# A change to a kernel

A Trainium2 kernel in raw Bass. Each change is traced through the code before it is run; then its result is given, and at the end why.

## The inputs

From the reference program:

~~~python
D_MODEL = 1024
BATCH = 1
SEQ = 1024
DEPTH = 1
GRID_W = 64
CTX_LEN = 256
N_MOD = 6
D_MIX = D_MODEL
D_REC = D_MIX // 2
REC_HEADS = 8
REC_HEAD_DIM = D_REC // REC_HEADS
CONV_W = 4
LRU_C = 8.0
D_POOL = D_MIX // 4
POOL_WINDOWS = (2, 4, 8, 16)
POOL_GROUP = D_POOL // len(POOL_WINDOWS)
D_FOUR = D_MIX - D_REC - D_POOL
FOUR_HEADS = 4
FOUR_HEAD_DIM = D_FOUR // FOUR_HEADS
D_IN = 2 * D_REC + D_POOL + D_FOUR
N_GROUPS = 4
EXPERTS_PER_GROUP = 4
N_EXPERTS = N_GROUPS * EXPERTS_PER_GROUP
TOP_K_EXPERT = 2
D_EXPERT = 512
EPS = 1e-6
kernel_name = 'hybrid_rglru_pool_fourier_hmoe_dit'
~~~

The reference program's inputs, by name, type and shape:

~~~text
x: float32 [1, 1024, 1024]
c: float32 [1, 1024]
ctx: float32 [1, 256, 1024]
c_ctx: float32 [1024]
mod_w: float32 [1, 1024, 6144]
mod_b: float32 [1, 6144]
norm_mix_g: float32 [1, 1024]
norm_ffn_g: float32 [1, 1024]
w_in: float32 [1, 1024, 1536]
conv_w: float32 [1, 4, 512]
conv_b: float32 [1, 512]
rec_gate_a_w: float32 [1, 2, 8, 64, 64]
rec_gate_a_b: float32 [1, 2, 512]
rec_gate_x_w: float32 [1, 2, 8, 64, 64]
rec_gate_x_b: float32 [1, 2, 512]
rec_lambda: float32 [1, 2, 512]
pool_w: float32 [1, 4, 64, 64]
pool_scale: float32 [1, 256]
fourier_w: float32 [1, 4, 64, 64]
w_out: float32 [1, 1024, 1024]
router_group_w: float32 [1, 1024, 4]
router_group_b: float32 [1, 4]
router_expert_w: float32 [1, 1024, 16]
router_expert_b: float32 [1, 16]
expert_w_gate: float32 [1, 16, 1024, 512]
expert_w_up: float32 [1, 16, 1024, 512]
expert_w_down: float32 [1, 16, 512, 1024]
final_norm_g: float32 [1024]
~~~

## The kernel

This version passes the check below. Parts that the changes do not touch are left out, as marked.

~~~python
from contextlib import ExitStack
import numpy as np
import concourse.bass as bass
from concourse import mybir
F32 = mybir.dt.float32
F32R = mybir.dt.float32r
BF16 = mybir.dt.bfloat16
I32 = mybir.dt.int32
ALU = mybir.AluOpType
ACT = mybir.ActivationFunctionType
AX = mybir.AxisListType
P = 128
D = 1024
KD = D // P
SEQ = 1024
NT = SEQ // P
CTX = 256
NC_ = CTX // P
ROWS, COLS = 16, 64
D_REC, D_POOL, D_FOUR = 512, 256, 256
D_IN = 2 * D_REC + D_POOL + D_FOUR
NI = D_REC // P
TOT = CTX + SEQ
HALF = 512
GRID_PAD = 8
NE, NG, EPG = 16, 4, 4
DE = 512
KE = DE // P
EPS = 1e-6
GELU_C = float(np.sqrt(2.0 / np.pi))
MAXT = SEQ * 2 // P + NE
TAB = MAXT + 2
NFLD = 5
CO = {}
# ... lines 35 to 40 left out
NCONST = _at
PV = {}
# ... lines 43 to 47 left out
NPV = _at
def constants():
    c = np.zeros((P, NCONST), np.float32)
    def put(name, value):
        c[:, CO[name][0]:CO[name][1]] = value
# ... lines 53 to 62 left out
        for half in range(2):
# ... lines 64 to 81 left out
def build(nc, x, c, ctx, c_ctx, mod_w, mod_b, norm_mix_g, norm_ffn_g, w_in, conv_w, conv_b, gate_a_w, gate_a_b,
          gate_x_w, gate_x_b, lam, pool_w, pool_scale, fourier_w, w_out, rg_w, rg_b, re_w, re_b, wg, wu, wd,
          final_g, consts, dft, out):
    xn_d = nc.dram_tensor("normed_rows", [SEQ, D], F32).ap()
    x1_d = nc.dram_tensor("mixed_rows", [SEQ, D], F32).ap()
    y_d = nc.dram_tensor("expert_rows", [MAXT, P, D], F32).ap()
    es = ExitStack()
    with es:
# ... lines 90 to 92 left out
        def at(name, shape, dt, off):
            size = int(np.prod(shape[1:])) * (2 if dt == BF16 else 4)
            assert base + off + size <= end, (name, base + off + size - end)
            free_at[0] = max(free_at[0], off + size)
            return nc.alloc_sbuf_tensor_at(name, list(shape), dt, offset=base + off)
        cursor = [0]
        def keep(name, shape, dt=F32):
            off = cursor[0]
            size = int(np.prod(shape[1:])) * (2 if dt == BF16 else 4)
            cursor[0] += (size + 31) // 32 * 32
            return at(name, shape, dt, off)
        def sem(name):
            return es.enter_context(nc.semaphore(name))
        bank = [es.enter_context(nc.psum_tensor(f"bank{i}", [P, HALF], F32)) for i in range(8)]
# ... lines 107 to 116 left out
        LG = keep("LG", [P, NT, NG + NE])
# ... lines 118 to 121 left out
        PHASE = cursor[0]
        def K(name):
            return cst[:, CO[name][0]:CO[name][1]]
        ident, ones = K("ident"), K("ones")
        def V(name, i=None):
            a, b = PV[name]
            return pv[:, a:b] if i is None else pv[:, a + i:a + i + 1]
        o = PHASE
        hT = at("hT", [P, KD, SEQ], F32, o)
        wout_sb = at("wout_sb", [P, KD, D], F32, o); o += 32768
        yT = at("yT", [P, KD, SEQ], F32, o)
        xt = at("xt", [P, NT, D], F32, o); o += 32768
        hTc = at("hTc", [P, KD, CTX], F32, o)
        scr = at("scr", [P, D], F32, o)
        shr = at("shr", [P, D], F32, o + 4096); o += 8192
        wring = at("wring", [P, 3, KD, P], F32, o); o += 12288
        dring = at("dring", [P, 3, SEQ], F32, o - 12288)
        mring = at("mring", [P, 2, KD, 256], F32, o)
        gff = at("gff", [P, D], F32, o); o += 16384
        macc = at("macc", [P, D], F32, o); o += 4096
        rec0 = o
        RH = [at(f"RH{d}", [P, TOT], F32, o + 5120 * d) for d in range(2)]
        IH = [at(f"IH{d}", [P, TOT], F32, o + 10240 + 5120 * d) for d in range(2)]
        AA = [at(f"AA{d}", [P, TOT], F32, o + 20480 + 5120 * d) for d in range(2)]
        Q = at("Q", [P, TOT], F32, o + 30720); o += 35840
        mrow = at("mrow", [2, 2 * D], F32, rec0)
        U = [at(f"U{d}", [P, TOT], F32, o + 5120 * d) for d in range(2)]; o += 10240
        ZPL = TOT + 6
# ... lines 150 to 169 left out
        NX = 3
# ... lines 171 to 175 left out
        WP = at("WP", [P, KE, 2, 3 * D], F32R, o); o += KE * 2 * 3 * D * 4
        raw = at("raw", [P, KE, 3 * D], F32, o); o += KE * 3 * D * 4
# ... lines 178 to 183 left out
        RK = at("RK", [P, NE, NT], F32, o); o += 512
        rkt = at("rkt", [P, NT], F32, o); o += 32
        RV = at("RV", [P, NE, NT, NFLD], BF16, o); o += 1280
# ... lines 187 to 191 left out
        R_ = {}
# ... lines 193 to 209 left out
        fx = at("fx", [P, NT, D], F32, PHASE + 98304)
# ... lines 211 to 214 left out
        s_mcol = sem("mod_rows_copied")
# ... lines 216 to 218 left out
        s_gb2 = sem("mix_gate_bias_in")
        s_gb5 = sem("ffn_gate_bias_in")
        s_gf = sem("final_gain_in")
        s_bd0 = sem("blockdiag_zeroed")
        s_mod = [sem(f"modw_in{n}") for n in range(4)]
        s_modu = sem("modw_used_by_pe")
        s_modv = sem("modw_used_by_dve")
        s_win = [sem(f"win_in{n}") for n in range(3)]
        s_dft = [sem(f"dft_in{n}") for n in range(3)]
        s_dftu = sem("dft_used")
        s_wout = sem("wout_in")
        s_zero = sem("zero_row")
        s_zero_d = sem("sums_zeroed")
        s_pvp = sem("params_transposed")
        s_pv = sem("params_ready")
        s_sil = sem("silu_tanh")
        s_silu = sem("silu_ready")
# ... lines 236 to 241 left out
        s_z = sem("z_ready")
# ... lines 243 to 249 left out
        s_y = sem("recurrent_done")
# ... lines 251 to 255 left out
        s_py = sem("pool_ready")
        s_csw = sem("csw_product")
        s_cswc = sem("csw_ready")
        s_fc = sem("dft_copied")
        s_fy = sem("fourier_ready")
# ... lines 261 to 289 left out
        s_logu = [sem(f"gate_up_split{j}") for j in range(KE)]
# ... lines 291 to 314 left out
        s_tpa = sem("h_ready_scalar")
        s_tpv = sem("h_ready_vector")
        s_hgu = sem("gate_up_hi")
        s_hdn = sem("down_hi")
        s_pch = sem("prepare_chain")
        s_fg = [sem(f"expert_rows_in{n}") for n in range(NT)]
        s_gb3 = sem("shift_bias_in")
        s_gb4 = sem("scale_bias_in")
        s_gff = sem("ffn_gain_in")
        s_fl = [sem(f"x1_back{n}") for n in range(2)]
        s_fx1 = sem("final_sum")
        s_fs = sem("final_square")
        s_fm = sem("final_mean")
        s_fr = sem("final_root")
        s_fo = sem("final_row")
        s_out = sem("out_stored")
        COLT = [("x", 0), ("g", 0), ("p", 0), ("x", 1), ("g", 1), ("p", 1), ("x", 2), ("g", 2), ("x", 3), ("g", 3),
                ("f", 0), ("f", 1)]
        OFF = {"x": 0, "g": D_REC, "p": 2 * D_REC, "f": 2 * D_REC + D_POOL}
        GATES_AFTER = {("p", 0): 0, ("p", 1): 1, ("g", 2): 2, ("g", 3): 3}
        UNITS = [(ct, part) for ct in COLT for part in ((("c",) if ct[0] == "x" else ()) + (0, 1))]
        UNIT = {u: n for n, u in enumerate(UNITS)}
        GPARTS = [(CTX, HALF), (CTX + HALF, HALF), (0, CTX)]
        GUNITS = [(i, d, g, q) for i in range(NI) for d in range(2) for g in range(2) for q in range(3)]
        NMC = 6 * D // 256
        MORD = (0, 1, 2, 5, 3, 4)
        mod_slot = lambda n: n % 4 if n < 2 * MCH else n % 2
        mod_fill = lambda n: n // 4 + 1 if n < 2 * MCH else 2 * MCH // 4 + (n - 2 * MCH) // 2 + 1
        XPARTS = (range(0, 2), range(2, 6), range(6, 10))
        MCH = D // 256
        block = es.enter_context(nc.Block())
        @block.sync
        def _(sp):
# ... lines 348 to 355 left out
            for name, src in prows:
                sp.dma_start(prow[PV[name][0]:PV[name][1], :], src).then_inc(s_prow, 16)
            xv = x[0].rearrange("(t p) d -> p t d", p=P)
            mv = mod_w[0].rearrange("(k p) n -> p k n", p=P)
            def load_mod(n):
                if 4 <= n < 2 * MCH + 2:
                    sp.wait_ge(s_modu, n - 3)
                if n >= 2 * MCH + 2:
                    sp.wait_ge(s_modv, n - 1 - 2 * MCH)
                a = MORD[n // MCH] * D + n % MCH * 256
                slot = mod_slot(n)
                sp.dma_start(mslot[slot], mv[:, :, a:a + 256]).then_inc(s_mod[slot], 16)
# ... lines 368 to 370 left out
            def load_win(n):
                if n >= 3:
                    sp.wait_ge(s_z, UNIT[(COLT[n - 3], 1)] + 1)
                a = OFF[COLT[n][0]] + COLT[n][1] * P
                sp.dma_start(wring[:, n % 3], wv[:, :, a:a + P]).then_inc(s_win[n % 3], 16)
# ... lines 376 to 392 left out
            sp.dma_start(g2[:], mod_b[0:1, 2 * D:3 * D].partition_broadcast(P).rearrange("p a n -> p (a n)"))\
                .then_inc(s_gb2, 16)
            sp.wait_ge(s_zero, 1)
            for r in range(NE, MAXT):
# ... lines 397 to 399 left out
            for n in range(3, len(COLT)):
# ... lines 401 to 403 left out
                        load_mod(mod_next)
                        mod_next += 1
                if n == 5:
                    sp.wait_ge(s_zero_d, 16 * (MAXT - NE))
                    sp.dma_start(g5[:], everywhere(mod_b[0:1, 5 * D:6 * D])).then_inc(s_gb5, 16)
            sp.dma_start(shr[:], everywhere(mod_b[0:1, 3 * D:4 * D])).then_inc(s_gb3, 16)
            sp.dma_start(scr[:], everywhere(mod_b[0:1, 4 * D:5 * D])).then_inc(s_gb4, 16)
            load_mod(NMC - 2)
            load_mod(NMC - 1)
            sp.wait_ge(s_z, len(UNITS))
            for k in range(NT):
                if k >= 3:
                    sp.wait_ge(s_dftu, k - 2)
                sp.dma_start(dring[:, k % 3], dft[k * P:(k + 1) * P, :]).then_inc(s_dft[k % 3], 16)
                if k == 2:
                    sp.wait_ge(s_modv, 4 * MCH)
                    sp.dma_start(gff[:], everywhere(norm_ffn_g[0:1])).then_inc(s_gff, 16)
            for half in range(2):
                sp.dma_start(wout_sb[:, 4 * half:4 * half + 4],
                             w_out[0].rearrange("(k p) n -> p k n", p=P)[:, 4 * half:4 * half + 4]).then_inc(s_wout, 16)
            sp.wait_ge(s_y, NI)
            for t in range(NX):
                sp.dma_start(xr[t][:], xv[:, t]).then_inc(s_xr[t], 16)
            x1v = x1_d.rearrange("(t p) d -> p t d", p=P)
            xnv = xn_d.rearrange("(t p) d -> p t d", p=P)
            for t in range(NT):
                sp.wait_ge(s_x1, t + 1)
                sp.dma_start(x1v[:, t], xr[t % NX][:]).then_inc(s_x1d[t % NX], 16)
                sp.wait_ge(s_xn, t + 1)
                sp.dma_start(xnv[:, t], xs[t % 2][:]).then_inc(s_xnd[t % 2], 16)
# ... lines 434 to 436 left out
            def load_gate_up(e, j):
                for g, w in enumerate((wg, wu)):
                    a = w[0, e] if isinstance(e, int) else w[0, e].rearrange("a k n -> (a k) n")
                    sp.dma_start(raw[:, j, g * D:(g + 1) * D].rearrange("p (k n) -> p k n", n=HALF),
                                 a[2 * P * j:2 * P * (j + 1), :].rearrange("(k p) n -> p k n", p=P)).then_inc(s_rgu[j], 16)
            def load_down(e, j):
                a = wd[0, e] if isinstance(e, int) else wd[0, e].rearrange("a h n -> (a h) n")
                sp.dma_start(raw[:, j, 2 * D:], a[j * P:(j + 1) * P, :]).then_inc(s_rdn[j], 16)
            sp.wait_ge(s_lg, NT)
            for n in range(NX):
# ... lines 447 to 454 left out
            with sp.Fori(1, NE) as e:
                for j in range(KE):
                    sp.wait_ge(s_logu[j], e)
                    load_gate_up(bass.ds(e, 1), j)
                for j in range(KE):
                    sp.wait_ge(s_lod[j], e)
                    load_down(bass.ds(e, 1), j)
            for j in range(KE):
                sp.wait_ge(s_logu[j], NE)
                sp.wait_ge(s_lod[j], NE)
            for h in range(2):
                sp.dma_start(fx[:, 4 * h:4 * h + 4], x1v[:, 4 * h:4 * h + 4]).then_inc(s_fl[h], 16)
            sp.dma_start(gfin[:], final_g.partition_broadcast(P)).then_inc(s_gf, 16)
            ov = out[0].rearrange("(t p) d -> p t d", p=P)
            for t in range(NT):
                sp.wait_ge(s_fo, t + 1)
                sp.dma_start(ov[:, t], fb[t][:]).then_inc(s_out, 16)
            sp.wait_ge(s_out, 16 * NT)
        @block.gpsimd
        def _(pool):
# ... lines 475 to 484 left out
            def link(ins):
                chain[0] += 1
                ins.then_inc(s_pc, 1)
                pool.wait_ge(s_pc, chain[0])
            def add(o_, a_, b_):
                return pool.tensor_tensor(o_, a_, b_, ALU.add)
            for m in range(2):
# ... lines 492 to 520 left out
                link(pool.tensor_tensor(C0[:, :, 0:COLS], C0[:, :, 0:COLS], icc.to_broadcast([P, ROWS, COLS]),
                                        ALU.mult))
                pool.tensor_tensor(z, C0[:, :, 0:COLS], z, ALU.subtract).then_inc(s_pd, 1)
            def hold(n):
                pool.wait_ge(s_held, n + 1)
                pool.tensor_tensor(held[:], held[:], held[:], ALU.mult).then_inc(s_held, 1)
            def split_down(e1, j):
                pool.wait_ge(s_hdn, 4 * e1 + j + 1)
                pool.tensor_tensor(WP[:, j, 1, 2 * D:], raw[:, j, 2 * D:], WP[:, j, 0, 2 * D:].bitcast(F32),
                                   ALU.subtract).then_inc(s_lod[j], 1)
            def gather(q):
                pool.wait_ge(s_ids, q + 1)
                if not isinstance(q, int):
                    hold(q - 2)
                pool.indirect_dma_start(out=xg[:], out_offset=None, in_=xn_d,
                                        in_offset=bass.IndirectOffsetOnAxis(ap=idg[:, 0:1], axis=0)).then_inc(s_xg, 16)
            for n in range(2):
                pool.wait_ge(s_xnd[n], 16 * (NT // 2))
            gather(0)
            pool.wait_ge(s_xgt, 2)
            gather(1)
            for j in range(KE):
                split_down(0, j)
            W = pool.value_load(tab[0:1, 3, 0:1], min_val=NE, max_val=MAXT)
            with pool.Fori(0, MAXT // 2) as it:
                with pool.If(2 * it < W):
                    for par in range(2):
                        s = 2 * it + par
                        L = pool.value_load(tab[0:1, 2, bass.ds(s, 1)], min_val=0, max_val=1)
# ... lines 550 to 568 left out
        def _(pe):
# ... lines 570 to 620 left out
            def gates(i):
                pe.wait_ge(s_conv, i + 1)
                for d in range(2):
                    for g in range(2):
                        for q, (a, w) in enumerate(GPARTS):
                            n = GUNITS.index((i, d, g, q))
                            if n >= 3:
                                pe.wait_ge(s_gu, n - 2)
                            pe.matmul(bank[4 + n % 3][:, 0:w], bdg[:, 2 * d + g, i, :], U[i % 2][:, a:a + w],
                                      start=True, stop=True).then_inc(s_g, 1)
            def mod_product(m, h):
                i = MORD.index(m) - 2
                pe.wait_ge(s_macc, i + 1)
                if i + h:
                    pe.wait_ge(s_mrow, 2 * i + h)
                pe.matmul(bank[7][:], ones, macc[:, h * HALF:(h + 1) * HALF], start=True,
                          stop=True).then_inc(s_m25, 1)
            MOD_AFTER = {3: [(2, 0)], 4: [(2, 1)], 6: [(5, 0)], 7: [(5, 1)], 8: [(3, 0)], 9: [(3, 1)],
# ... lines 639 to 646 left out
            NU = len(UNITS)
            pe.wait_ge(s_zu, NU)
            pe.wait_ge(s_pd, 2)
            for i in range(NT):
                u = NU + i
                pe.wait_ge(s_zu, u - 3)
                for m, zf in enumerate((zf0, zf1)):
                    mm = pe.matmul(bank[u % 4][:, m * 256:(m + 1) * 256], zf[:, i * P:(i + 1) * P], csw[:, m, :],
                                   start=True, stop=True)
                mm.then_inc(s_z, 1)
            pe.wait_ge(s_mrow, 8)
            pe.wait_ge(s_gu, len(GUNITS))
            for m in range(2):
                for h in range(2):
                    q = 2 * m + h
                    if q >= 2:
                        pe.wait_ge(s_py, q - 1)
                    pe.matmul(bank[6 + q % 2][:], wpb[:, m, :], yT[:, 4 + m, h * HALF:(h + 1) * HALF], start=True,
                              stop=True).then_inc(s_pm, 1)
            pe.wait_ge(s_zu, NU + NT)
            for k in range(NT):
                pe.wait_ge(s_dft[k % 3], 16 * (k // 3 + 1))
                for m in range(2):
                    pe.matmul(bank[4 + m][:, 0:1], Vf[:, k, m, 0:P], K("alt"), start=k == 0, stop=k == NT - 1)
                    pe.matmul(bank[m][:], Vf[:, k, m, 0:P], dring[:, k % 3, 0:HALF], start=k == 0, stop=k == NT - 1)
                    mm = pe.matmul(bank[2 + m][:], Vf[:, k, m, P:2 * P], dring[:, k % 3, HALF:], start=k == 0,
                                   stop=k == NT - 1)
                mm.then_inc(s_dftu, 1)
            pe.wait_ge(s_wout, 32)
            pe.wait_ge(s_y, NI)
            pe.wait_ge(s_py, 4)
            pe.wait_ge(s_fy, 2)
            def out_proj(t):
                for h in range(2):
                    u = 2 * t + h
                    if u >= 4:
                        pe.wait_ge(s_mixu, u - 3)
                    for k in range(KD):
                        mm = pe.matmul(bank[u % 4][:], yT[:, k, t * P:(t + 1) * P],
                                       wout_sb[:, k, h * HALF:(h + 1) * HALF], start=k == 0, stop=k == KD - 1)
                    mm.then_inc(s_mix, 1)
            def turn(t):
                pe.wait_ge(s_xn, t + 1)
                if t >= 1:
                    pe.wait_ge(s_h2, t)
                for k in range(KD):
                    mm = pe.transpose(bank[4 + k // 4][:, (k % 4) * P:(k % 4 + 1) * P], xs[t % 2][:, k * P:(k + 1) * P],
                                      ident)
                mm.then_inc(s_t2, 1)
            def logits(t):
                pe.wait_ge(s_h2, t + 1)
                if t >= 1:
                    pe.wait_ge(s_lg, t)
                for k in range(KD):
                    mm = pe.matmul(bank[6][:, 0:NG + NE], h2[:, k, :], rw[:, k, :], start=k == 0, stop=k == KD - 1)
                mm.then_inc(s_lgp, 1)
# ... lines 703 to 719 left out
            mm.then_inc(s_rk, 1)
            def slot_numbers(q, E1, first=False):
                pe.wait_ge(s_oh, q + 1)
                if not first or q:
                    pe.wait_ge(s_idf, q)
                for i in range(NT):
                    mm = pe.matmul(bank[2][:, 0:NFLD], oh[:, i, :],
                                   RV[:, E1, i, :] if isinstance(E1, int) else
                                   RV[:, bass.ds(E1, 1), i, :].rearrange("p a n -> p (a n)"),
                                   start=i == 0, stop=i == NT - 1)
                mm.then_inc(s_idx, 1)
            def turn_rows(q, r):
                if r == 0:
                    pe.wait_ge(s_xg, 16 * q + 16)
                for k in range(4):
                    kk = 4 * r + k
                    mm = pe.transpose(bank[(3, 6)[r]][:, k * P:(k + 1) * P], xg[:, kk * P:(kk + 1) * P], ident)
                mm.then_inc(s_xgt, 1)
# ... lines 738 to 751 left out
            def turn_hidden(s, h):
                pe.wait_ge(s_hid, 2 * s + h + 1)
                for j in range(2 * h, 2 * h + 2):
                    mm = pe.transpose(bank[(7, 0)[h]][:, j * P:(j + 1) * P], sg[:, j * P:(j + 1) * P], ident)
                mm.then_inc(s_hT, 1)
# ... lines 757 to 771 left out
            W = pe.value_load(tab[0:1, 3, 0:1], min_val=NE, max_val=MAXT)
# ... lines 773 to 775 left out
            with pe.Fori(0, MAXT // 2) as it:
                with pe.If(2 * it < W):
                    for par in range(2):
                        s = 2 * it + par
                        E = pe.value_load(tab[0:1, 0, bass.ds(s, 1)], min_val=0, max_val=NE - 1)
# ... lines 781 to 794 left out
        def _(act):
            A_ = act.activation
# ... lines 797 to 801 left out
            act.wait_ge(s_lam, 1)
            A_(lamw[:, 1], lamw[:, 0], ACT.Exp, scale=-1.0).then_inc(s_lame, 1)
            for b, tiles in enumerate(XPARTS):
                if b < 2:
                    act.wait_ge(s_modu, 2 * b + 2)
                    act.dma_start(xt[:, 4 * b:4 * b + 4], xv[:, 4 * b:4 * b + 4]).then_inc(s_x[b + 1], 16)
                act.wait_ge(s_x[b], 16)
                for t in tiles:
                    src = ctxt[:, t] if t < NC_ else xt[:, t - NC_]
                    if t >= 2:
                        act.wait_ge(s_ss, t - 1)
                    A_(AA[t % 2][:, 0:D], src, ACT.Square, accum_out=stat[:, t:t + 1]).then_inc(s_ss, 1)
                act.wait_ge(s_ms, b + 1)
                cols = stat[:, tiles[0]:tiles[-1] + 1]
                A_(cols, cols, ACT.Sqrt).then_inc(s_sq, 1)
            for b in range(4):
                act.wait_ge(s_modu, 2 * b + 2)
                A_(mrow[:, b * HALF:(b + 1) * HALF], bank[b][0:2, :], ACT.Copy).then_inc(s_mcol, 1)
            def h_unit(n):
                part = n // KD
                k = n % KD
                g = 1 if part == 0 else 0
                dst = hTc[:, k, :] if part == 0 else hT[:, k, (part - 1) * HALF:part * HALF]
                return k, g, dst, bank[n % 4][:, 0:CTX if part == 0 else HALF]
            act.wait_ge(s_scsh, 1)
            for n in range(0, 3 * KD, 2):
                k, g, dst, src = h_unit(n)
                act.wait_ge(s_tpe, n + 1)
                A_(dst, src, ACT.Identity, scale=sc_mix[:, k, g:g + 1], bias=sh_mix[:, k, g:g + 1]).then_inc(s_tpa, 1)
            act.wait_ge(s_csw, 1)
            A_(csw[:].rearrange("p m n -> p (m n)"), bank[7][:], ACT.Copy).then_inc(s_cswc, 1)
            def take_x(i):
                if i == 0:
# ... lines 835 to 837 left out
                if i >= 2:
                    act.wait_ge(s_y, i - 1)
                for part in ("c", 0, 1):
                    u = UNIT[(("x", i), part)]
                    act.wait_ge(s_z, u + 1)
                    w = CTX if part == "c" else HALF
                    zo = 2 if part == "c" else CTX + 5 + part * HALF
# ... lines 845 to 848 left out
            def take_g(i):
                if i >= 2:
                    act.wait_ge(s_y, i - 1)
                if i >= 1:
                    act.wait_ge(s_gel, i)
                for part in (0, 1):
                    u = UNIT[(("g", i), part)]
                    act.wait_ge(s_z, u + 1)
                    A_(gz[i % 2][:, part * HALF:(part + 1) * HALF], bank[u % 4][:], ACT.Copy)
                    A_(gt[:, part * HALF:(part + 1) * HALF], bank[u % 4][:], ACT.Square).then_inc(s_zu, 1)
            def gelu_tanh(i):
                act.wait_ge(s_gp, i + 1)
                A_(gt[:], gt[:], ACT.Tanh, scale=GELU_C).then_inc(s_gth, 1)
            def take_p(m):
                for part in (0, 1):
                    u = UNIT[(("p", m), part)]
                    act.wait_ge(s_z, u + 1)
                    A_(yT[:, 4 + m, part * HALF:(part + 1) * HALF], bank[u % 4][:], ACT.Copy).then_inc(s_zu, 1)
            def take_f(m):
                if m == 0:
                    act.wait_ge(s_m25, 8)
                else:
                    act.wait_ge(s_conv, NI)
                for part in (0, 1):
                    u = UNIT[(("f", m), part)]
                    act.wait_ge(s_z, u + 1)
                    A_((zf0, zf1)[m][:, part * HALF:(part + 1) * HALF], bank[u % 4][:], ACT.Copy).then_inc(s_zu, 1)
# ... lines 876 to 892 left out
            def rec_root(i):
                for d in range(2):
                    act.wait_ge(s_rm, 2 * i + d + 1)
                    A_(RH[d][:], RH[d][:], ACT.Sqrt, scale=0.25).then_inc(s_rr, 1)
# ... lines 897 to 920 left out
            NU = len(UNITS)
            for i in range(NT):
                act.wait_ge(s_z, NU + i + 1)
                A_(Vf[:, i].rearrange("p m n -> p (m n)"), bank[(NU + i) % 4][:], ACT.Copy).then_inc(s_zu, 1)
            for q in range(4):
                m, h = q // 2, q % 2
                act.wait_ge(s_pm, q + 1)
                A_(yT[:, 4 + m, h * HALF:(h + 1) * HALF], bank[6 + q % 2][:], ACT.Copy, scale=V("psc", m)).then_inc(s_py, 1)
            act.wait_ge(s_dftu, NT)
            act.wait_ge(s_y, NI)
            for m in range(2):
                A_((gt, Q)[m][:, 0:HALF], bank[m][:], ACT.Copy).then_inc(s_fc, 1)
            for t in range(NT):
                act.wait_ge(s_x1, t + 1)
                A_(xm[t % 2][:], xr[t % NX][:], ACT.Square, accum_out=stat[:, 10 + t:11 + t]).then_inc(s_ss2, 1)
                act.wait_ge(s_ms2, t + 1)
                A_(stat[:, 18 + t:19 + t], stat[:, 10 + t:11 + t], ACT.Sqrt).then_inc(s_rt2, 1)
                act.wait_ge(s_t2, t + 1)
                if t >= 1:
# ... lines 940 to 947 left out
            def hi_gate_up(e1, j):
                act.wait_ge(s_rgu[j], 32 * e1 + 32)
                A_(WP[:, j, 0, 0:2 * D], raw[:, j, 0:2 * D], ACT.Copy).then_inc(s_hgu, 1)
            def hi_down(e1, j):
                act.wait_ge(s_rdn[j], 16 * e1 + 16)
                A_(WP[:, j, 0, 2 * D:], raw[:, j, 2 * D:], ACT.Copy).then_inc(s_hdn, 1)
            def hi_rows(q, p2, r):
                act.wait_ge(s_xgt, 2 * q + r + 1)
                A_(xp[:, p2, 0, 4 * r:4 * r + 4, :], bank[(3, 6)[r]][:].rearrange("p (k n) -> p k n", n=P),
                   ACT.Copy).then_inc(s_xgh, 1)
            for n in range(2):
                act.sem_inc(s_ys[n], 16)
# ... lines 960 to 966 left out
            W = act.value_load(tab[0:1, 3, 0:1], min_val=NE, max_val=MAXT)
            with act.Fori(0, MAXT // 2) as it:
                with act.If(2 * it < W):
                    for par in range(2):
                        s = 2 * it + par
                        L = act.value_load(tab[0:1, 2, bass.ds(s, 1)], min_val=0, max_val=1)
# ... lines 973 to 1003 left out
        def _(dve):
            chain = [0]
            def link(ins):
                chain[0] += 1
                ins.then_inc(s_dv, 1)
                dve.wait_ge(s_dv, chain[0])
# ... lines 1010 to 1063 left out
            def conv(i):
                dve.wait_ge(s_zu, UNIT[(("x", i), 1)] + 1)
                for a, b, w in ((0, 0, CTX), (CTX, CTX + 3, SEQ)):
                    u = U[i % 2][:, a:a + w]
                    for tap in (0, 1, 3):
                        ins = stt(out=u, in0=zpad[:, b + tap:b + tap + w], scalar=V("convw", tap * NI + i), in1=u,
                                  op0=ALU.mult, op1=ALU.add)
                        if tap != 3:
                            link(ins)
                ins.then_inc(s_conv, 1)
            def gelu_poly(i):
                dve.wait_ge(s_zu, UNIT[(("g", i), 1)] + 1)
                link(ts(gt[:], gt[:], 0.044715, 1.0, ALU.mult, ALU.add))
                tt(gt[:], gt[:], gz[i % 2][:], ALU.mult).then_inc(s_gp, 1)
            def gelu_end(i):
                dve.wait_ge(s_gth, i + 1)
                stt(out=gz[i % 2][:], in0=gt[:], scalar=1.0, in1=gz[i % 2][:], op0=ALU.add,
                    op1=ALU.mult).then_inc(s_gel, 1)
            def rec_input(i):
                for d in range(2):
                    dve.wait_ge(s_ra, 2 * i + d + 1)
                    stt(out=IH[d][:], in0=IH[d][:], scalar=1.0, in1=U[i % 2][:], op0=ALU.add, op1=ALU.mult)
                    if d:
                        dve.wait_ge(s_rm, 2 * i + 1)
                    link(tt(Q[:], AA[d][:], AA[d][:], ALU.mult))
                    stt(out=RH[d][:], in0=Q[:], scalar=1.0, in1=RH[d][:], op0=ALU.add, op1=ALU.mult).then_inc(s_rm, 1)
            def rec_scan(i):
                for d in range(2):
                    dve.wait_ge(s_rr, 2 * i + d + 1)
                    link(tt(IH[d][:], IH[d][:], RH[d][:], ALU.mult))
                    if d == 0:
                        link(dve.tensor_tensor_scan(RH[0][:], AA[0][:], IH[0][:], 0.0, ALU.mult, ALU.add))
                    else:
                        r = lambda b_, lo, hi: b_[:, lo:hi][:, ::-1]
                        link(dve.tensor_tensor_scan(r(RH[1], 0, CTX), r(AA[1], 0, CTX), r(IH[1], 0, CTX), 0.0,
                                                    ALU.mult, ALU.add))
                        link(dve.tensor_tensor_scan(r(RH[1], CTX, TOT), r(AA[1], CTX, TOT), r(IH[1], CTX, TOT),
                                                    RH[1][:, 0:1], ALU.mult, ALU.add))
                link(tt(RH[0][:, CTX:], RH[0][:, CTX:], RH[1][:, CTX:], ALU.add))
                stt(out=yT[:, i, :], in0=gz[i % 2][:], scalar=0.5, in1=RH[0][:, CTX:], op0=ALU.mult,
                    op1=ALU.mult).then_inc(s_y, 1)
            def mod_sums(m):
                for q in range(MCH):
                    n = MORD.index(m) * MCH + q
                    dve.wait_ge(s_mod[mod_slot(n)], 16 * mod_fill(n))
                    dst = macc[:, q * 256:(q + 1) * 256]
                    for k in range(KD):
                        ck = silu_c[:, 0, k:k + 1]
                        if k == 0:
                            link(ts(dst, mring[:, n % 2, k, :], ck, None, ALU.mult))
                        else:
                            ins = stt(out=dst, in0=mring[:, n % 2, k, :], scalar=ck, in1=dst, op0=ALU.mult,
                                      op1=ALU.add)
                            if k < KD - 1:
                                link(ins)
                    ins.then_inc(s_modv, 1)
                    dve.wait_ge(s_modv, n + 1 - 2 * MCH)
                dve.memset(stat[:, 62:63], 0.0).then_inc(s_macc, 1)
            def mod_end(m, h):
                i = MORD.index(m) - 2
                g = {2: g2, 5: g5, 3: shr, 4: scr}[m]
                dve.wait_ge({2: s_gb2, 5: s_gb5, 3: s_gb3, 4: s_gb4}[m], 16)
                dve.wait_ge(s_m25, 2 * i + h + 1)
                tt(g[:, h * HALF:(h + 1) * HALF], g[:, h * HALF:(h + 1) * HALF], bank[7][:], ALU.add).then_inc(s_mrow, 1)
                if (m, h) == (4, 1):
                    dve.wait_ge(s_mrow, 8)
                    dve.wait_ge(s_gff, 16)
                    link(stt(out=scr[:], in0=scr[:], scalar=1.0, in1=gff[:], op0=ALU.add, op1=ALU.mult))
            conv(0)
            gelu_poly(0)
            mod_sums(2)
            gelu_end(0)
            rec_input(0)
            for i, (m, m_next) in enumerate(((2, 5), (5, 3), (3, 4))):
# ... lines 1138 to 1142 left out
                mod_sums(m_next)
                gelu_end(i + 1)
                rec_input(i + 1)
            rec_scan(3)
            mod_end(4, 0)
            mod_end(4, 1)
            for m in range(2):
                dve.wait_ge(s_fc, m + 1)
                cs = (gt, Q)[m]
                tt(yT[:, 6 + m, 0:HALF], cs[:, 0:HALF], bank[2 + m][:], ALU.add)
                tt(yT[:, 6 + m, HALF + 1:SEQ][:, ::-1], cs[:, 1:HALF], bank[2 + m][:, 1:HALF], ALU.subtract)
                dve.tensor_copy(yT[:, 6 + m, HALF:HALF + 1], bank[4 + m][:, 0:1]).then_inc(s_fy, 1)
            for t in range(NT + 1):
                if t < NT:
                    xb, tmp = xr[t % NX], xm[t % 2]
                    dve.wait_ge(s_xr[t % NX], 16 * (t // NX + 1))
                    for h in range(2):
                        dve.wait_ge(s_mix, 2 * t + h + 1)
                        tt(tmp[:, h * HALF:(h + 1) * HALF], bank[(2 * t + h) % 4][:], g2[:, h * HALF:(h + 1) * HALF],
# ... lines 1162 to 1183 left out
            def b4(a):
                return a.unsqueeze(2).to_broadcast([P, NT, 4])
            def first_max(src, mx, hot, key, km):
                link(dve.tensor_reduce(mx, src, AX.X, ALU.max))
                link(tt(key, src, b4(mx), ALU.is_equal))
                link(tt(key, key, f4, ALU.mult))
                link(dve.tensor_reduce(km, key, AX.X, ALU.max))
                link(tt(hot, key, b4(km), ALU.is_equal))
# ... lines 1192 to 1277 left out
            def lo_gate_up(e1, j):
                dve.wait_ge(s_hgu, 4 * e1 + j + 1)
                tt(WP[:, j, 1, 0:2 * D], raw[:, j, 0:2 * D], WP[:, j, 0, 0:2 * D].bitcast(F32),
                   ALU.subtract).then_inc(s_logu[j], 1)
            NLINK = 2
            def plink(q, ins, k):
                ins.then_inc(s_pch, 1)
                dve.wait_ge(s_pch, NLINK * q + k)
            def prepare_slots(q, E1, T1):
                rk1 = RK[:, E1, :] if isinstance(E1, int) else RK[:, bass.ds(E1, 1), :].rearrange("p a n -> p (a n)")
                s0 = K("slot0")[:, 0:1] if isinstance(T1, int) else K("slot0")[:, bass.ds(T1, 1)]
                plink(q, ts(rkt[:], rk1, s0, None, ALU.subtract), 1)
                if not isinstance(q, int) or q:
                    dve.wait_ge(s_idx, q)
                tt(oh[:], K("iota").unsqueeze(1).to_broadcast([P, NT, P]),
                   rkt[:].unsqueeze(2).to_broadcast([P, NT, P]), ALU.is_equal).then_inc(s_oh, 1)
            def slot_ids(q):
                dve.wait_ge(s_idx, q + 1)
                if not isinstance(q, int) or q:
                    dve.wait_ge(s_pch, NLINK * q)
                dve.tensor_copy(idf[:, 0:NFLD], bank[2][:, 0:NFLD]).then_inc(s_idf, 1)
                dve.wait_ge(s_idf, q + 1)
                if not isinstance(q, int) or q:
                    dve.wait_ge(s_xg, 16 * q)
                tt(idg[:], idf[:, 0:1], idf[:, 1:2], ALU.add).then_inc(s_ids, 1)
            def slot_gates(q, p2):
                dve.tensor_reduce(gcol[:, p2], idf[:, 2:5], AX.X, ALU.add).then_inc(s_pch, 1)
            def lo_rows(q, p2, r):
                dve.wait_ge(s_xgh, 2 * q + r + 1)
                tt(xp[:, p2, 1, 4 * r:4 * r + 4, :], bank[(3, 6)[r]][:].rearrange("p (k n) -> p k n", n=P),
                   xp[:, p2, 0, 4 * r:4 * r + 4, :].bitcast(F32), ALU.subtract).then_inc(s_xgr, 1)
            dve.sem_inc(s_ye, 2)
            E1 = dve.value_load(tab[0:1, 0, 1:2], min_val=0, max_val=NE - 1)
            T1 = dve.value_load(tab[0:1, 1, 1:2], min_val=0, max_val=TAB - 1)
            prepare_slots(0, 0, 0)
            slot_ids(0)
            slot_gates(0, 0)
            prepare_slots(1, E1, T1)
            slot_ids(1)
            slot_gates(1, 1)
            for j in range(KE):
                lo_gate_up(0, j)
            for r in range(2):
                lo_rows(0, 0, r)
            W = dve.value_load(tab[0:1, 3, 0:1], min_val=NE, max_val=MAXT)
            with dve.Fori(0, MAXT // 2) as it:
                with dve.If(2 * it < W):
                    for par in range(2):
                        s = 2 * it + par
                        L = dve.value_load(tab[0:1, 2, bass.ds(s, 1)], min_val=0, max_val=1)
                        E1 = dve.value_load(tab[0:1, 0, bass.ds(s + 1, 1)], min_val=0, max_val=NE - 1)
# ... lines 1329 to 1343 left out
                        for h in range(2):
                            dve.wait_ge(s_hfr, 2 * s + h + 1)
                            tt(hp[:, 1, 2 * h:2 * h + 2, :],
                               bank[(7, 0)[h]][:, h * 2 * P:(h + 1) * 2 * P].rearrange("p (k n) -> p k n", n=P),
                               hp[:, 0, 2 * h:2 * h + 2, :].bitcast(F32), ALU.subtract).then_inc(s_hps, 1)
                        for r in range(2):
                            lo_rows(s + 1, 1 - par, r)
# ... lines 1351 to 1356 left out
                        for h in range(2):
                            hs = slice(h * HALF, (h + 1) * HALF)
                            stt(out=ysc[:, par, hs], in0=bank[4 + h][:], scalar=gcol[:, par, 0:1], in1=g5[:, hs],
                                op0=ALU.mult, op1=ALU.mult).then_inc(s_ye, 1)
                        dve.wait_ge(s_ye, 2 * s + 4)
                        slot_gates(s + 2, par)
            for h in range(2):
                dve.wait_ge(s_fl[h], 16)
            dve.wait_ge(s_gf, 16)
            def final_sum(t):
                dve.wait_ge(s_fg[t], 32)
                link(tt(fa[t][:], fa[t][:], fb[t][:], ALU.add))
                tt(fx[:, t], fx[:, t], fa[t][:], ALU.add).then_inc(s_fx1, 1)
            def final_row(t):
                dve.wait_ge(s_fs, t + 1)
                ts(stat[:, 28 + t:29 + t], stat[:, 28 + t:29 + t], 1.0 / D, EPS, ALU.mult, ALU.add).then_inc(s_fm, 1)
                dve.wait_ge(s_fr, t + 1)
                link(dve.reciprocal(stat[:, 36 + t:37 + t], stat[:, 36 + t:37 + t]))
                stt(out=fb[t][:], in0=fx[:, t], scalar=stat[:, 36 + t:37 + t], in1=gfin[:], op0=ALU.mult,
                    op1=ALU.mult).then_inc(s_fo, 1)
# ... lines 1377 to 1381 left out
_INS = ["x", "c", "ctx", "c_ctx", "mod_w", "mod_b", "norm_mix_g", "norm_ffn_g", "w_in", "conv_w", "conv_b",
# ... lines 1383 to 1385 left out
def kernel(**inputs):
# ... lines 1387 to 1391 left out
    for name in _INS + ["consts", "dft"]:
        a = {"consts": packed, "dft": dft}[name] if name in ("consts", "dft") else np.ascontiguousarray(inputs[name])
        arrays[f"in_{name}"] = a
        args.append(nc.dram_tensor(f"in_{name}", a.shape, mybir.dt.from_np(a.dtype), kind="ExternalInput").ap())
    args.append(nc.dram_tensor("result", (1, SEQ, D), F32, kind="ExternalOutput").ap())
# ... lines 1397 to 1400 left out
~~~

## The check

Each version is built for the chip and then run in the instruction-level simulator with its race detector on. The run must end, and the outputs must be finite and agree with the reference within bounds. A version can fail by a data race, a semaphore race, a deadlock, NaN or inf, wrong values, a read of memory that it has not written, or a refusal by the build. The simulator fills memory that was never written with NaN and refuses most reads of bytes that still belong to an earlier tile. The race detector takes semaphore waits and drains, with what follows from them, as order. Queue order serves between TensorE's matmuls and transposes, except in the row-tile case below; on another engine it does not order a compute instruction's write after an earlier compute instruction's read, whatever the distance. It also counts as data races, when nothing orders them, two engines on one PSUM bank and 32-partition quadrant, reads included; two matmuls from different row tiles of one tiling mode into one bank and quadrant; and two Pool instructions in which different Q7 cores both read or both write the same 16 partitions, the cores being counted from each operand's start partition. A wait on an engine's compute instruction covers its earlier compute instructions. Most reads of SBUF or PSUM bytes last written under another tensor's name are refused, padding included.

## Change 1, to the kernel above

~~~diff
--- before.py
+++ after.py
@@ -140,6 +140,10 @@
         gff = at("gff", [P, D], F32, o); o += 16384
         macc = at("macc", [P, D], F32, o); o += 4096
         rec0 = o
+        w_hi = at("w_hi", [P, KD, D], F32R, PHASE + 73728)
+        y_hi = at("y_hi", [P, KD, SEQ], F32R, rec0 + 35840)
+        w_lo = at("w_lo", [P, KD, D], F32R, PHASE)
+        y_lo = at("y_lo", [P, KD, SEQ], F32R, PHASE + 32768)
         RH = [at(f"RH{d}", [P, TOT], F32, o + 5120 * d) for d in range(2)]
         IH = [at(f"IH{d}", [P, TOT], F32, o + 10240 + 5120 * d) for d in range(2)]
         AA = [at(f"AA{d}", [P, TOT], F32, o + 20480 + 5120 * d) for d in range(2)]
@@ -226,7 +230,8 @@
         s_win = [sem(f"win_in{n}") for n in range(3)]
         s_dft = [sem(f"dft_in{n}") for n in range(3)]
         s_dftu = sem("dft_used")
-        s_wout = sem("wout_in")
+        s_wout = [sem(f"wout_in{n}") for n in range(2)]
+        s_sph, s_spl, s_scr = sem("split_hi"), sem("split_lo"), sem("ffn_scale_ready")
         s_zero = sem("zero_row")
         s_zero_d = sem("sums_zeroed")
         s_pvp = sem("params_transposed")
@@ -318,16 +323,19 @@
         s_hdn = sem("down_hi")
         s_pch = sem("prepare_chain")
         s_fg = [sem(f"expert_rows_in{n}") for n in range(NT)]
-        s_gb3 = sem("shift_bias_in")
-        s_gb4 = sem("scale_bias_in")
+        s_gb3 = sem("shift_scale_bias_in")
         s_gff = sem("ffn_gain_in")
-        s_fl = [sem(f"x1_back{n}") for n in range(2)]
+        s_fl = sem("x1_back")
         s_fx1 = sem("final_sum")
         s_fs = sem("final_square")
         s_fm = sem("final_mean")
         s_fr = sem("final_root")
         s_fo = sem("final_row")
         s_out = sem("out_stored")
+        SPLIT = [("w", 4), ("w", 5), ("w", 6), ("w", 7), ("y", 0), ("y", 1), ("y", 2), ("y", 3), ("w", 3), ("y", 4),
+                 ("w", 0), ("w", 1), ("w", 2), ("y", 5), ("y", 6), ("y", 7)]
+        EARLY = 10
+        K_ORDER = (4, 3, 0, 1, 2, 5, 6, 7)
         COLT = [("x", 0), ("g", 0), ("p", 0), ("x", 1), ("g", 1), ("p", 1), ("x", 2), ("g", 2), ("x", 3), ("g", 3),
                 ("f", 0), ("f", 1)]
         OFF = {"x": 0, "g": D_REC, "p": 2 * D_REC, "f": 2 * D_REC + D_POOL}
@@ -407,7 +415,7 @@
                     sp.wait_ge(s_zero_d, 16 * (MAXT - NE))
                     sp.dma_start(g5[:], everywhere(mod_b[0:1, 5 * D:6 * D])).then_inc(s_gb5, 16)
             sp.dma_start(shr[:], everywhere(mod_b[0:1, 3 * D:4 * D])).then_inc(s_gb3, 16)
-            sp.dma_start(scr[:], everywhere(mod_b[0:1, 4 * D:5 * D])).then_inc(s_gb4, 16)
+            sp.dma_start(scr[:], everywhere(mod_b[0:1, 4 * D:5 * D])).then_inc(s_gb3, 16)
             load_mod(NMC - 2)
             load_mod(NMC - 1)
             sp.wait_ge(s_z, len(UNITS))
@@ -415,12 +423,13 @@
                 if k >= 3:
                     sp.wait_ge(s_dftu, k - 2)
                 sp.dma_start(dring[:, k % 3], dft[k * P:(k + 1) * P, :]).then_inc(s_dft[k % 3], 16)
+                if k in (2, 3):
+                    h = 3 - k
+                    sp.dma_start(wout_sb[:, 4 * h:4 * h + 4],
+                                 w_out[0].rearrange("(k p) n -> p k n", p=P)[:, 4 * h:4 * h + 4]).then_inc(s_wout[h], 16)
                 if k == 2:
                     sp.wait_ge(s_modv, 4 * MCH)
                     sp.dma_start(gff[:], everywhere(norm_ffn_g[0:1])).then_inc(s_gff, 16)
-            for half in range(2):
-                sp.dma_start(wout_sb[:, 4 * half:4 * half + 4],
-                             w_out[0].rearrange("(k p) n -> p k n", p=P)[:, 4 * half:4 * half + 4]).then_inc(s_wout, 16)
             sp.wait_ge(s_y, NI)
             for t in range(NX):
                 sp.dma_start(xr[t][:], xv[:, t]).then_inc(s_xr[t], 16)
@@ -463,7 +472,7 @@
                 sp.wait_ge(s_logu[j], NE)
                 sp.wait_ge(s_lod[j], NE)
             for h in range(2):
-                sp.dma_start(fx[:, 4 * h:4 * h + 4], x1v[:, 4 * h:4 * h + 4]).then_inc(s_fl[h], 16)
+                sp.dma_start(fx[:, 4 * h:4 * h + 4], x1v[:, 4 * h:4 * h + 4]).then_inc(s_fl, 16)
             sp.dma_start(gfin[:], final_g.partition_broadcast(P)).then_inc(s_gf, 16)
             ov = out[0].rearrange("(t p) d -> p t d", p=P)
             for t in range(NT):
@@ -534,6 +543,10 @@
                     hold(q - 2)
                 pool.indirect_dma_start(out=xg[:], out_offset=None, in_=xn_d,
                                         in_offset=bass.IndirectOffsetOnAxis(ap=idg[:, 0:1], axis=0)).then_inc(s_xg, 16)
+            for j in range(2):
+                pool.wait_ge(s_hgu, j + 1)
+                pool.tensor_tensor(WP[:, j, 1, 0:2 * D], raw[:, j, 0:2 * D], WP[:, j, 0, 0:2 * D].bitcast(F32),
+                                   ALU.subtract).then_inc(s_logu[j], 1)
             for n in range(2):
                 pool.wait_ge(s_xnd[n], 16 * (NT // 2))
             gather(0)
@@ -672,18 +685,19 @@
                     mm = pe.matmul(bank[2 + m][:], Vf[:, k, m, P:2 * P], dring[:, k % 3, HALF:], start=k == 0,
                                    stop=k == NT - 1)
                 mm.then_inc(s_dftu, 1)
-            pe.wait_ge(s_wout, 32)
-            pe.wait_ge(s_y, NI)
-            pe.wait_ge(s_py, 4)
-            pe.wait_ge(s_fy, 2)
             def out_proj(t):
                 for h in range(2):
                     u = 2 * t + h
                     if u >= 4:
                         pe.wait_ge(s_mixu, u - 3)
-                    for k in range(KD):
-                        mm = pe.matmul(bank[u % 4][:], yT[:, k, t * P:(t + 1) * P],
-                                       wout_sb[:, k, h * HALF:(h + 1) * HALF], start=k == 0, stop=k == KD - 1)
+                    for i, k in enumerate(K_ORDER):
+                        if u == 0:
+                            pe.wait_ge(s_spl, 1 + max(SPLIT.index(("w", k)), SPLIT.index(("y", k))))
+                        cols, toks = slice(h * HALF, (h + 1) * HALF), slice(t * P, (t + 1) * P)
+                        pe.matmul(bank[u % 4][:], y_hi[:, k, toks], w_hi[:, k, cols], start=i == 0, stop=False)
+                        pe.matmul(bank[u % 4][:], y_hi[:, k, toks], w_lo[:, k, cols], start=False, stop=False)
+                        mm = pe.matmul(bank[u % 4][:], y_lo[:, k, toks], w_hi[:, k, cols], start=False,
+                                       stop=i == KD - 1)
                     mm.then_inc(s_mix, 1)
             def turn(t):
                 pe.wait_ge(s_xn, t + 1)
@@ -805,6 +819,10 @@
                 if b < 2:
                     act.wait_ge(s_modu, 2 * b + 2)
                     act.dma_start(xt[:, 4 * b:4 * b + 4], xv[:, 4 * b:4 * b + 4]).then_inc(s_x[b + 1], 16)
+                else:
+                    for q in range(4):
+                        act.wait_ge(s_modu, 2 * q + 2)
+                        A_(mrow[:, q * HALF:(q + 1) * HALF], bank[q][0:2, :], ACT.Copy).then_inc(s_mcol, 1)
                 act.wait_ge(s_x[b], 16)
                 for t in tiles:
                     src = ctxt[:, t] if t < NC_ else xt[:, t - NC_]
@@ -814,9 +832,6 @@
                 act.wait_ge(s_ms, b + 1)
                 cols = stat[:, tiles[0]:tiles[-1] + 1]
                 A_(cols, cols, ACT.Sqrt).then_inc(s_sq, 1)
-            for b in range(4):
-                act.wait_ge(s_modu, 2 * b + 2)
-                A_(mrow[:, b * HALF:(b + 1) * HALF], bank[b][0:2, :], ACT.Copy).then_inc(s_mcol, 1)
             def h_unit(n):
                 part = n // KD
                 k = n % KD
@@ -926,10 +941,28 @@
                 m, h = q // 2, q % 2
                 act.wait_ge(s_pm, q + 1)
                 A_(yT[:, 4 + m, h * HALF:(h + 1) * HALF], bank[6 + q % 2][:], ACT.Copy, scale=V("psc", m)).then_inc(s_py, 1)
+            def split_hi(i):
+                what, k = SPLIT[i]
+                if what == "w":
+                    act.wait_ge(s_wout[k // 4], 16)
+                    if k >= 3:
+                        act.wait_ge(s_scr, 1)
+                    A_(w_hi[:, k, :], wout_sb[:, k, :], ACT.Copy).then_inc(s_sph, 1)
+                else:
+                    if 4 <= k < 6:
+                        act.wait_ge(s_py, 2 * (k - 4) + 2)
+                    if k >= 5:
+                        act.wait_ge(s_fy, 2)
+                    A_(y_hi[:, k, :], yT[:, k, :], ACT.Copy).then_inc(s_sph, 1)
+            act.wait_ge(s_y, NI)
+            act.wait_ge(s_z, NU + NT)
+            for i in range(EARLY):
+                split_hi(i)
             act.wait_ge(s_dftu, NT)
-            act.wait_ge(s_y, NI)
             for m in range(2):
                 A_((gt, Q)[m][:, 0:HALF], bank[m][:], ACT.Copy).then_inc(s_fc, 1)
+            for i in range(EARLY, 2 * KD):
+                split_hi(i)
             for t in range(NT):
                 act.wait_ge(s_x1, t + 1)
                 A_(xm[t % 2][:], xr[t % NX][:], ACT.Square, accum_out=stat[:, 10 + t:11 + t]).then_inc(s_ss2, 1)
@@ -1122,13 +1155,13 @@
             def mod_end(m, h):
                 i = MORD.index(m) - 2
                 g = {2: g2, 5: g5, 3: shr, 4: scr}[m]
-                dve.wait_ge({2: s_gb2, 5: s_gb5, 3: s_gb3, 4: s_gb4}[m], 16)
+                dve.wait_ge({2: s_gb2, 5: s_gb5, 3: s_gb3, 4: s_gb3}[m], 16 if m in (2, 5) else 32)
                 dve.wait_ge(s_m25, 2 * i + h + 1)
                 tt(g[:, h * HALF:(h + 1) * HALF], g[:, h * HALF:(h + 1) * HALF], bank[7][:], ALU.add).then_inc(s_mrow, 1)
                 if (m, h) == (4, 1):
                     dve.wait_ge(s_mrow, 8)
                     dve.wait_ge(s_gff, 16)
-                    link(stt(out=scr[:], in0=scr[:], scalar=1.0, in1=gff[:], op0=ALU.add, op1=ALU.mult))
+                    stt(out=scr[:], in0=scr[:], scalar=1.0, in1=gff[:], op0=ALU.add, op1=ALU.mult).then_inc(s_scr, 1)
             conv(0)
             gelu_poly(0)
             mod_sums(2)
@@ -1146,12 +1179,21 @@
             rec_scan(3)
             mod_end(4, 0)
             mod_end(4, 1)
+            def split_lo(i):
+                what, k = SPLIT[i]
+                src, hi, lo = (wout_sb, w_hi, w_lo) if what == "w" else (yT, y_hi, y_lo)
+                dve.wait_ge(s_sph, i + 1)
+                tt(lo[:, k, :], src[:, k, :], hi[:, k, :].bitcast(F32), ALU.subtract).then_inc(s_spl, 1)
+            for i in range(EARLY):
+                split_lo(i)
             for m in range(2):
                 dve.wait_ge(s_fc, m + 1)
                 cs = (gt, Q)[m]
                 tt(yT[:, 6 + m, 0:HALF], cs[:, 0:HALF], bank[2 + m][:], ALU.add)
                 tt(yT[:, 6 + m, HALF + 1:SEQ][:, ::-1], cs[:, 1:HALF], bank[2 + m][:, 1:HALF], ALU.subtract)
                 dve.tensor_copy(yT[:, 6 + m, HALF:HALF + 1], bank[4 + m][:, 0:1]).then_inc(s_fy, 1)
+            for i in range(EARLY, 2 * KD):
+                split_lo(i)
             for t in range(NT + 1):
                 if t < NT:
                     xb, tmp = xr[t % NX], xm[t % 2]
@@ -1313,12 +1355,12 @@
             slot_ids(0)
             slot_gates(0, 0)
             prepare_slots(1, E1, T1)
+            lo_gate_up(0, 2)
             slot_ids(1)
             slot_gates(1, 1)
-            for j in range(KE):
-                lo_gate_up(0, j)
             for r in range(2):
                 lo_rows(0, 0, r)
+            lo_gate_up(0, 3)
             W = dve.value_load(tab[0:1, 3, 0:1], min_val=NE, max_val=MAXT)
             with dve.Fori(0, MAXT // 2) as it:
                 with dve.If(2 * it < W):
@@ -1360,8 +1402,7 @@
                                 op0=ALU.mult, op1=ALU.mult).then_inc(s_ye, 1)
                         dve.wait_ge(s_ye, 2 * s + 4)
                         slot_gates(s + 2, par)
-            for h in range(2):
-                dve.wait_ge(s_fl[h], 16)
+            dve.wait_ge(s_fl, 32)
             dve.wait_ge(s_gf, 16)
             def final_sum(t):
                 dve.wait_ge(s_fg[t], 32)
~~~

### Trace

1. The diff, in order.
- Allocation: `w_hi` at PHASE+73728, `y_hi` at rec0+35840, `w_lo` at PHASE (the bytes of `wout_sb`), `y_lo` at PHASE+32768 (the bytes of `yT`), all F32R, 32768 bytes each.
- Semaphores: `s_wout` becomes two; new `s_sph`, `s_spl`, `s_scr`; `s_gb4` folds into `s_gb3`; `s_fl` becomes one.
- Tables: `SPLIT` (16 entries), `EARLY` = 10, `K_ORDER`.
- SP: scale bias counted on `s_gb3`; `wout_sb` halves loaded at k = 2 and 3; `s_fl` counted to 32.
- Pool: low parts of gate/up for j = 0, 1 before the gathers.
- PE: four waits before `out_proj` removed; three F32R matmuls per k; waits on `s_spl` for u = 0.
- ACT: `mrow` copies moved before the third x batch; `split_hi`, ten entries before the `s_dftu` wait and the rest after the `s_fc` copies.
- DVE: `mod_end` waits, `s_scr`, `split_lo` in two parts, moved `lo_gate_up`, one `s_fl` wait.

2. Addresses relative to PHASE. `wring`/`dring` are 73728..86016, `mring` 86016..102400, `gff` 86016..90112, `macc` 102400..106496, and rec0 is 106496. So `w_hi` rows k = 0..2 lie on `dring`, 3..6 on `mring` (3 also on `gff`), and 7 on `macc`.
   Does a high part overwrite live bytes? For k >= 3 the line `act.wait_ge(s_scr, 1)` follows the DVE read of `gff` and the last `mod_sums`. DVE also waited for `s_m25` >= 8, which covers PE reads of `macc`. Rows 0..2 are entries 10..12, after `act.wait_ge(s_dftu, NT)`. These are closed.

3. `y_hi` starts at 142336, where `U` starts and `Q` ends. The tensors after `U` are declared in lines left out, so the places of `gt`, `zf0` and `Vf` cannot be formed. Among the waits shown are `s_y` >= 4, `s_z` >= NU+8, and for k >= 5 `s_fy` >= 2. The third covers the DVE reads of `gt`. The rest is undecided on the printed lines.

4. In-place low parts: `tt(lo[:, k, :], src[:, k, :], hi[:, k, :].bitcast(F32), ALU.subtract)` writes exactly the addresses that it reads as `src`. It waits for `s_sph` >= i+1, so ACT has finished reading `src`. Both inputs are SBUF operands starting at partition 0. PE reads the bytes under `w_lo` and `y_lo`, the names that wrote them. Rows 6 and 7 of `yT` have columns 0..511, 512 and 513..1023 written before `s_fy`, which ACT awaits. No fault.

5. Earlier load of `wout_sb` over `hT`: both halves follow `sp.wait_ge(s_z, len(UNITS))`, by which every product reading `hT` is done. Half 1 goes on `s_wout[1]` and half 0 on `s_wout[0]`, and `k // 4` picks the right one. No fault.

6. Is there a cycle? ACT entry 0 needs `s_scr`; DVE gives it after `s_gff`; SP issues that at k = 2 after `s_modv` >= 4*MCH, which DVE reaches earlier. Entry 8 (w3) needs `s_wout[0]`, issued at k = 3 after `s_dftu` >= 1. PE's DFT loop needs `s_mrow`, `s_py`, `s_zu` and `s_dft`, and none of these depends on the splits. No cycle here.

7. `out_proj(0)`, u = 0, `bank[0]`. The waits are 1 + max of the two indices:
   - k = 4: w4 at 0, y4 at 9, so `s_spl` >= 10.
   - k = 3: w3 at 8, y3 at 7, so 9.
   - k = 0: w0 at 10, y0 at 4, so 11.
   - k = 1, 2: 12 and 13; k = 5: y5 at 13, so 14; k = 7: 16.
   Operand readiness is covered in each case. Later u follow in PE order.

8. The removed block held `pe.wait_ge(s_fy, 2)`. It also kept PE off the DFT banks. The DFT loop leaves results in `bank[m]` (0, 1), `bank[2 + m]` and `bank[4 + m]`. ACT reads the first pair with `A_((gt, Q)[m][:, 0:HALF], bank[m][:], ACT.Copy).then_inc(s_fc, 1)`, and DVE reads the others before `s_fy`.
   Does any new wait replace it for `bank[0]`? ACT's order is `split_hi(0..9)`, wait `s_dftu` >= 8, read `bank[0]`, read `bank[1]`, then `split_hi(10..)`. `s_sph` reaches 10 with `split_hi(9)`, before the `bank[0]` read. DVE waits only for that 10 to run `split_lo(9)` and raise `s_spl` to 10. PE, having finished its DFT loop, passes `s_spl` >= 10 and issues the k = 4 matmul with `start=i == 0` into `bank[0]`.

9. Could something else order the two? `s_spl` = 11 would: it needs `s_sph` = 11, issued by ACT after both copies, but that guards only k = 0 onward. Six matmuls (three each for k = 4 and k = 3) go into `bank[0]` before it. DVE's `s_fc` wait stands after `split_lo(9)`, so `s_spl` = 10 says nothing about it. `if u >= 4: pe.wait_ge(s_mixu, u - 3)` does not apply at u = 0. The calls of `out_proj` are in lines left out that the diff does not alter. The other waits visible in the PE helpers defined after `out_proj`, such as `s_xn` in `turn`, need mixed rows and so follow `out_proj(0)`.

10. Consequence: ACT's copy of the DFT cosine sum and PE's first product share `bank[0]`, all quadrants, unordered. The Trainium skill's page on PSUM says the hardware neither arbitrates nor stalls when TensorE writes and ScalarE reads one bank and quadrant; it raises a collision error. If PE comes first the DFT result is lost as well. Banks 1, 2 and 3 are safe: u = 1..3 follow k = 5 of u = 0, whose `s_spl` >= 14 descends from `s_fy` >= 2.

11. Remaining places. `s_gb3` reaches 32 with both biases and `mod_end` waits for 32. `s_fl` reaches 32 and DVE waits for 32. `mrow` occupies rec0..rec0+8192 while the squares write `AA` at rec0+20480, so they are apart.

12. Pool's early split waits for `s_hgu` >= j+1 and writes rows j = 0, 1, while DVE does 2 and 3, so each `s_logu[j]` still gets its first increment once. ACT's order of `hi_gate_up(0, j)` against `hi_rows` is in lines left out. This lies later than step 8's place anyway.

13. Weighing: the missing order in steps 8 and 9 holds on every schedule, since no chain of waits joins ACT's `bank[0]` read to PE's first matmul there. It comes before the router and expert phases. The unseen placements in step 3 are only possible faults. The forecast is a data race on PSUM bank 0.

Verdict before the run: it fails with a data race (chance of passing: 5 in 100).

### Result

The version failed with a data race.

~~~text
PsumBankConflict: PSUM bank conflict (core 0): Activation READ(bank0) and the earlier PE WRITE(bank0) both use PSUM bank 0, partitions 0-31, and nothing orders them: the earlier instruction is PE instruction #515 and engine Activation is only synchronized with PE instructions through #513.
Prior Instruction I-1433 :  PE Matmult out=[dt.float32@bank0_set:[[512, 128], [1, 512]]] in=[dt.float32r@w_lo_78_set+4096:[[8192, 128], [1, 512]], dt.float32r@y_hi_77_set+4096:[[8192, 128], [1, 128]]] start_tensor_calc=False stop_tensor_calc=False tile_size=(128, 128) tile_position=(0, 0) 
Current Instruction I-2904 : ACT Activation wait:S[dft_used]>=8 out=[dt.float32@gt_94_set:[[1024, 128], [1, 512]]] in=[dt.float32@bank0_set:[[512, 128], [1, 512]], 0, 1, 0] func=ActivationFunctionType.Copy  update:S[dft_copied]++1
~~~

## Trying a fix

Steps 8 and 9 found this fault. PE #515, I-1433, is the `w_lo`/`y_hi` product for k = 4 in `bank[0]`; I-2904 is ACT's copy into `gt`. Its `dft_used` wait covers PE only through #513. PE must wait for `s_fc` before its first product.

~~~diff
--- before.py
+++ after.py
@@ -691,4 +691,6 @@
                     if u >= 4:
                         pe.wait_ge(s_mixu, u - 3)
+                    if u == 0:
+                        pe.wait_ge(s_fc, 1)
                     for i, k in enumerate(K_ORDER):
                         if u == 0:
~~~

The first `s_fc` increment completes ACT's `bank[0]` read, so every product of u = 0 follows it. ACT needs only the finished DFT loop, its ten early splits and their inputs, so no cycle forms. The second increment follows the counted one on ACT. Banks 1 to 3 stay behind `s_spl` >= 14. The remaining risk is a hidden overlap of `y_hi` with tensors on left-out lines, which weighs little. Chance of passing: 88 in 100.

The patched version passed the check.

The run confirms that `pe.wait_ge(s_fc, 1)` orders PE's first product after ACT's `bank[0]` copy, and it shows no second fault; the patched version was not run on a chip. The patch cures the fault with one wait. It gives up the overlap of the k = 4 and k = 3 products with that copy. The forecast's `y_hi` overlap concerned left-out lines, and the check found no fault there.

## Why change 1 failed

The rule is in the message and in the Trainium skill's page on PSUM: a TensorE write and a ScalarE read at once on one bank and quadrant raise a collision and can return wrong data. A run on a chip can go wrong in this way (not run). In the passing kernel `pe.wait_ge(s_fy, 2)` held PE back, since DVE reaches `s_fy` only after `s_fc`.

The trace in hindsight. Steps 8 and 9 decided it. Step 7's counts of 10, 9, 11, 12, 13, 14 and 16 recount correctly. Step 10's claim for banks 1 to 3 also holds, since entry 13 waits for `s_fy`. Step 3 left the places of `gt`, `zf0` and `Vf` open, step 9 rested on unseen `out_proj` calls, and step 12 on unseen ACT order. The patched version keeps all of those lines and passed, so the check found no fault in them.

To carry over. When a blanket wait before a matmul group is replaced by per-operand waits, check that the waits that remain still order the first write to each PSUM bank after the other engines' last accesses to the same 32-partition quadrants of that bank, and not only after the operands' readiness.
